# A change to a kernel

A Trainium2 kernel in raw Bass. Each change is traced through the code before it is run; then its result is given, and at the end why.

## The inputs

From the reference program:

~~~python
D_MODEL = 1024
BATCH = 1
SEQ = 256
DEPTH = 2
PLE_DIM = 256
NORM_EPS = 1e-6
MASK_VALUE = -1e30
SWA_Q_HEADS = 8
SWA_KV_HEADS = 2
SWA_HEAD_DIM = 64
SWA_WINDOW = 128
ROT_DIM = SWA_HEAD_DIM // 4
ROPE_THETA = 500000.0
GLA_HEADS = 4
GLA_DK = 64
GLA_DV = 128
GLA_GATE_RANK = 16
GLA_GATE_NORM = 16.0
GLA_CHUNK = 64
GDN_HEADS = 4
GDN_DK = 128
GDN_DV = 128
GDN_CONV = 4
GDN_CHUNK = 64
N_BRANCH = 3
N_GROUPS = 4
EXPERTS_PER_GROUP = 8
N_EXPERTS = N_GROUPS * EXPERTS_PER_GROUP
EXPERT_FF = 512
TOP_K = 2
MOE_BLOCK = 128
SWA_Q = SWA_Q_HEADS * SWA_HEAD_DIM
SWA_KV = SWA_KV_HEADS * SWA_HEAD_DIM
GLA_K = GLA_HEADS * GLA_DK
GLA_V = GLA_HEADS * GLA_DV
GDN_K = GDN_HEADS * GDN_DK
GDN_V = GDN_HEADS * GDN_DV
GDN_QKV = 2 * GDN_K + GDN_V
IN_SPLITS = (SWA_Q, SWA_KV, SWA_KV,
             GLA_K, GLA_K, GLA_V, GLA_GATE_RANK, GLA_V,
             GDN_QKV, GDN_HEADS, GDN_HEADS, GDN_V,
             N_BRANCH * D_MODEL)
IN_DIM = sum(IN_SPLITS)
~~~

The reference program's inputs, by name, type and shape:

~~~text
x: float32 [1, 256, 1024]
p: float32 [2, 1, 256, 256]
positions: int32 [1, 256]
attn_norm: float32 [2, 1024]
w_in: float32 [2, 1024, 7448]
q_norm: float32 [2, 64]
k_norm: float32 [2, 64]
sinks: float32 [2, 8]
gla_wa2: float32 [2, 16, 256]
gla_ba: float32 [2, 256]
gla_norm: float32 [2, 128]
gdn_conv: float32 [2, 4, 1536]
gdn_a_log: float32 [2, 4]
gdn_dt_bias: float32 [2, 4]
gdn_norm: float32 [2, 128]
w_br_a: float32 [2, 512, 1024]
w_br_b: float32 [2, 512, 1024]
w_br_c: float32 [2, 512, 1024]
w_o: float32 [2, 1024, 1024]
ffn_norm: float32 [2, 1024]
w_coarse: float32 [2, 1024, 4]
b_coarse: float32 [2, 4]
w_fine: float32 [2, 1024, 32]
b_fine: float32 [2, 32]
w_gate_e: float32 [2, 32, 1024, 512]
w_up_e: float32 [2, 32, 1024, 512]
w_down_e: float32 [2, 32, 512, 1024]
ple_norm: float32 [2, 1024]
w_ple_gate: float32 [2, 1024, 1024]
w_ple: float32 [2, 256, 1024]
~~~

## The kernel

This version passes the check below. Parts that the changes do not touch are left out, as marked.

~~~python
from contextlib import ExitStack
import numpy as np
import concourse.bass as bass
from concourse import mybir
F32 = mybir.dt.float32
I32 = mybir.dt.int32
ALU = mybir.AluOpType
ACT = mybir.ActivationFunctionType
AX = mybir.AxisListType
P = 128
D = 1024
SEQ = 256
T = SEQ // P
KT = D // P
EPS = 1e-6
BIG = 1e30
HEADS_A, KV_A, HD_A = 8, 2, 64
QK_A = (HEADS_A + KV_A) * HD_A
ROT = HD_A // 4
HALF = ROT // 2
H = 4
DK_B = 64
CHUNK = 64
RANK = 16
E = 32
GROUPS = 4
PER_GROUP = E // GROUPS
FF = 512
FT = FF // P
CAP = 32
TILES = P // CAP
FIRST_PASS = E // TILES
OVERFLOW = 16
UNITS = E + OVERFLOW
ROUNDS_LIMIT = FIRST_PASS + OVERFLOW // TILES
PLE = 256
SLOT = 8 * 520
C_AQ, C_AK, C_BQ, C_BK, C_BV, C_LR, C_BR = 0, 512, 768, 1024, 1280, 1792, 1808
C_CQKV, C_BETA, C_CG, C_GATE = 2320, 3856, 3864, 4376
STATIC = [
# ... lines 41 to 50 left out
 J_GA0, J_WA, J_GA1, J_WO0, J_WO1, J_ROUTER, J_PG0, J_PG1, J_PLE) = range(24)
BEFORE_MOE = J_ROUTER + 1
NS = len(STATIC)
# ... lines 54 to 56 left out
LEVELS = 6
FIRST_TABLES = ("ident", "eps", "eps4", "one")
# ... lines 59 to 82 left out
    at, off, parts = {}, 0, []
    for name, a in sorted(t.items(), key=lambda item: item[0] not in FIRST_TABLES):
        at[name] = (off, a.shape[1])
# ... lines 86 to 88 left out
TABLE_AT, TABLES = _tables()
FIRST_N = sum(TABLE_AT[name][1] for name in FIRST_TABLES)
INV_FREQ = np.float32(1.0) / np.float32(500000.0) ** (np.arange(0, ROT, 2, dtype=np.float32) / np.float32(ROT))
ROWS = {"qk_gain": QK_A, "gla_norm": 128, "gdn_norm": 128, "sinks": HEADS_A, "dt_bias": H, "a_log": H,
# ... lines 93 to 97 left out
ROW_N = _o
COLS = {"attn_norm": KT, "ffn_norm": KT, "ple_norm": KT, "conv": 48}
# ... lines 100 to 103 left out
COL_N = _o
class Signal:
    def __init__(self, sem, per):
        self.sem, self.per = sem, per
    def at(self, layer, k):
        return layer * self.per + k
def build(nc, a):
    with ExitStack() as ctx:
        _build(nc, a, ctx)
def _build(nc, a, ctx):
    L_N = a["x_layers"]
    def sb(name, shape, dt=F32):
        return ctx.enter_context(nc.sbuf_tensor(name, shape, dt))
    def signal(name, per=1):
        return Signal(ctx.enter_context(nc.semaphore(name)), per)
# ... lines 119 to 126 left out
    hT = sb("hT", [P, KT, SEQ])
# ... lines 128 to 130 left out
    work = sb("work", [P, 3 * SLOT + 16384])
    ps = ctx.enter_context(nc.psum_tensor("ps", [P, 8, 512], F32))
    class Arena:
        def __init__(self, ap):
            self.ap, self.off, self.size = ap, 0, ap.shape[1]
        def take(self, *dims, at=None):
            n = int(np.prod(dims))
            off = self.off if at is None else at
            if at is None:
                self.off += n
            assert off + n <= self.size, (off + n, self.size)
            v = self.ap[:, off:off + n]
            if len(dims) == 2:
                return v.rearrange("p (a b) -> p a b", a=dims[0])
            if len(dims) == 3:
                return v.rearrange("p (a b c) -> p a b c", a=dims[0], b=dims[1])
            return v
    A = Arena(work[:, 3 * SLOT:])
    scratch = Arena(work[:, 0:3 * SLOT])
    def table(name):
        o, n = TABLE_AT[name]
        return tab[:, o:o + n]
    def row(name):
        o, n = ROW_AT[name]
        return rows[:, o:o + n]
    def col(name):
        o, n = COL_AT[name]
        return cols[:, o:o + n]
    ident = table("ident")
    causal, after = table("causal"), table("after")
    ct = A.take(T, 1536)
    kT_c = A.take(4, SEQ)
    kbT_c = A.take(4, SEQ)
    qT_c = A.take(4, SEQ)
    qdT_c = A.take(4, SEQ)
    cg = A.take(T, 512)
    br = A.take(T, 512)
    bt = A.take(T, 1024)
    aq = A.take(T, 768)
    yT = A.take(4, SEQ)
    tmpA = A.take(T, 512)
    tmpk = scratch.take(T, 512)
    kg = scratch.take(T, 512)
    kd = scratch.take(T, 512)
    decT = scratch.take(T, 4, P)
    AT = scratch.take(T, 4, P)
    lower = scratch.take(T, 4, P)
    X = scratch.take(T, 4, P)
    XT = scratch.take(T, 4, P)
    Pm = scratch.take(T, 4, P)
    attG = scratch.take(T, 4, P)
# ... lines 182 to 189 left out
    def in_h(i):
        return h_flat[:, 512 * i:512 * (i + 1)].rearrange("p (t n) -> p t n", t=T)
    eb, enb, ea = in_h(0), in_h(1), in_h(2)
    qe, ke, kdb = eb, enb, ea
    Sb = scratch.take(3, 2, 256, at=4 * 1024)
    dum = scratch.take(2, 256, at=4 * 1024 + 1536)
    qeT = scratch.take(2, SEQ, at=6 * 1024)
    keT = scratch.take(2, SEQ, at=6 * 1024 + 512)
    attB = scratch.take(T, 4, P, at=8 * 1024)
    y_of = [scratch.take(T, 512, at=at) for at in (0, 7 * 1024, 0)]
    sq_of = [scratch.take(T, 512, at=at) for at in (1024, 2 * 1024)]
    merged = scratch.take(T, D, at=9 * 1024)
    kswap = scratch.take(T, P, at=11 * 1024)
    kTa = scratch.take(SEQ, at=11 * 1024 + 256)
    kTb = scratch.take(SEQ, at=11 * 1024 + 512)
    scores = A.take(HEADS_A, 3 * P, at=0)
    pT = A.take(24, P, at=3072)
    qT_a = qdT_c
    QUAD = TILES * 1024
    def in_slot(c):
        return work[:, c * QUAD:(c + 1) * QUAD].rearrange("p (j k n) -> p j k n", j=TILES, k=2)
    def down_slot(k):
        at = work[:, 4 * QUAD:5 * QUAD] if k == 0 else ring[:, k - 1, 0:QUAD]
        return at.rearrange("p (j n) -> p j n", j=TILES)
    M = Arena(work[:, 5 * QUAD:])
    sel = M.take(T, TILES, CAP)
    selw = M.take(T, TILES, CAP)
    selwT = M.take(SEQ)
    xgT = M.take(KT, P)
    sig = M.take(FF)
    act_h = M.take(FF)
    hgT = M.take(FT, P)
    ye = M.take(D)
    lg = M.take(T, 36)
    oh_g = M.take(T, GROUPS)
    msk_g = M.take(T, GROUPS)
    fm = M.take(T, E)
    tmpe = M.take(T, E)
# ... lines 228 to 234 left out
    more = M.take(E, SEQ // CAP - 1)
    over_n = M.take(E)
    cum_a = M.take(E)
    cum_b = M.take(E)
    over_total = M.take(1)
    over_rounds = M.take(1)
    quarter = M.take(4)
    unit_off = M.take(OVERFLOW)
    row_f = M.take(64)
    pin = M.take(T, PLE)
    pinT = act_h.rearrange("p (k n) -> p k n", k=2)
    gtmp = xgT.rearrange("p k n -> p (k n)").rearrange("p (t n) -> p t n", t=T)
    hT_flat = hT.rearrange("p k n -> p (k n)")
    unit_of = hT_flat[:, 0:OVERFLOW * E].rearrange("p (v e) -> p v e", v=OVERFLOW)
    unit_lo = hT_flat[:, OVERFLOW * E:2 * OVERFLOW * E].rearrange("p (v e) -> p v e", v=OVERFLOW)
    unit_x = hT_flat[:, 2 * OVERFLOW * E:4 * OVERFLOW * E].rearrange("p (t v e) -> p t v e", t=T, v=OVERFLOW)
    tbl = sb("tbl", [1, L_N * 64], I32)
    base_f = sb("base_f", [P, 1])
    so = [0]
    def sm(*dims):
        n = int(np.prod(dims))
        v = small[:, so[0]:so[0] + n]
        so[0] += n
        assert so[0] <= 512
        if len(dims) == 2:
            return v.rearrange("p (a b) -> p a b", a=dims[0])
        if len(dims) == 3:
            return v.rearrange("p (a b c) -> p a b c", a=dims[0], b=dims[1])
        return v
# ... lines 264 to 304 left out
    s_static_used = signal("static_chunk_used", NS)
# ... lines 306 to 355 left out
    s_gt_p = signal("merge_products", 9)
    s_gt_e = signal("merge_gate_tanhs", 12)
    s_mg = signal("merge_added", 12)
# ... lines 359 to 373 left out
    s_tra_p = signal("swa_transposed")
    s_tra = signal("swa_transposed_taken")
    s_sc_p = signal("scores_products", T)
    s_sc = signal("scores_masked", T)
    s_sx = signal("scores_centered")
    s_pe = signal("probs_ready")
    s_pt_p = signal("probs_transposed", 6)
    s_pt = signal("probs_taken", 6)
    s_pv = signal("pv_products", T)
    s_mT_p = signal("merged_transposed", 4)
    s_mT = signal("merged_taken", 4)
    s_wo = signal("wo_products", 2)
    s_x = signal("x_updated", 2 * T)
    s_rt = signal("router_exp_args", 2)
    s_rte = signal("router_exps", 2)
    s_ch = signal("chosen_ready")
    s_pos_p = signal("positions_summed")
    s_tbl = signal("rounds_planned")
    s_units = signal("overflow_units_planned")
    s_init = signal("moe_zeroed")
# ... lines 394 to 416 left out
    BEFORE, ROUNDS_AT, LAST = UNITS, UNITS + 1, UNITS + 2
    def plan(eng, L, at, lo, hi):
        return eng.value_load(tbl[0:1, bass.ds(L * 64 + at, 1)], min_val=lo, max_val=hi)
    block = ctx.enter_context(nc.Block())
    def slot_view(j):
        name, c0, n = STATIC[j]
        kt = {"w_br_a": 4, "w_br_b": 4, "w_br_c": 4, "w_ple": 2}.get(name, KT)
        return ring[:, j % 3, 0:kt * n].rearrange("p (k n) -> p k n", k=kt)
    def chunk_used(L, j):
        return L * NS + 3 + j + 1
    def slot_loaded(L, j):
        return 16 * (L * (NS // 3) + j // 3 + 1)
    @block.sync
    def _(sp):
        sp.dma_start(posi[:, :], a["positions"].rearrange("(t p) -> p t", p=P),
                     allow_slow_non_contiguous=True).then_inc(s_posi.sem, 16)
        sp.dma_start(x[:, :, :], a["x"].rearrange("(t p) d -> p t d", p=P)).then_inc(s_x0.sem, 16)
        sp.dma_start(tab[:, 0:FIRST_N], a["tables"][:, 0:FIRST_N]).then_inc(s_tab0.sem, 16)
        w_gate = a["w_gate_e"].rearrange("l e (p k) n -> (l e) p (k n)", k=KT)
        w_up = a["w_up_e"].rearrange("l e (p k) n -> (l e) p (k n)", k=KT)
        w_down = a["w_down_e"].rearrange("l e (p k) n -> (l e) p (k n)", k=FT)
        def one(ap, i):
            return ap[bass.ds(i, 1)]
        with sp.Fori(0, L_N) as L:
            sp.wait_ge(s_par_used.sem, s_par_used.at(L, 1))
            sp.dma_start(cols[:, :], one(a["cols"], L).rearrange("l p n -> (l p) n")).then_inc(s_par.sem, 16)
            sp.dma_start(rows[:, :], one(a["rows"], L).rearrange("l n -> (l n)").partition_broadcast(P)
                         ).then_inc(s_par.sem, 16)
            sp.dma_start(wa2[:, :], one(a["wa2"], L).rearrange("l k n -> (l k) n")).then_inc(s_par.sem, 16)
            def load_static(j):
                name, c0, n = STATIC[j]
                kt = slot_view(j).shape[1]
                src = one(a[name], L)[:, :, c0:c0 + n].rearrange("l (p k) n -> (l p) k n", k=kt)
                sp.dma_start(slot_view(j), src).then_inc(s_slot[j % 3].sem, 16)
            for j in range(BEFORE_MOE):
                if j != J_AQ:
                    sp.wait_ge(s_static_used.sem, chunk_used(L, j - 2 if j == J_BK else j - 3))
                load_static(j)
            def load_quarters(matrix, experts, c, place, signal_):
                for j in range(TILES):
                    src = one(matrix, experts[j])[:, :, c * 1024:(c + 1) * 1024].rearrange("l p n -> (l p) n")
                    sp.dma_start(place[:, j], src).then_inc(signal_.sem, 16)
            def in_place(c):
                return in_slot(c).rearrange("p j k n -> p j (k n)")
            def load_in(matrix, experts, c):
                load_quarters(matrix, experts, c, in_place(c), s_in[c])
            def load_down(experts, k):
                load_quarters(w_down, experts, k, down_slot(k), s_dn[k])
            first = [L * E + j for j in range(TILES)]
            sp.wait_ge(s_mT.sem, s_mT.at(L, 4))
            for c in range(4):
                load_in(w_gate, first, c)
            load_down(first, 0)
            for c in range(3):
                sp.wait_ge(s_static_used.sem, chunk_used(L, BEFORE_MOE + c - 3))
                load_down(first, c + 1)
            sp.wait_ge(s_tbl.sem, L + 1)
            base = plan(sp, L, BEFORE, 0, 4096)
            n_rounds = plan(sp, L, ROUNDS_AT, FIRST_PASS, ROUNDS_LIMIT)
            for c in range(4):
                sp.wait_ge(s_in_used.sem, 8 * base + (c + 1))
                if c == 3:
                    sp.wait_ge(s_units.sem, L + 1)
                load_in(w_up, first, c)
            with sp.Fori(0, n_rounds - 1) as g:
                prev = base + g
                experts = [L * E + plan(sp, L, 4 * g + (4 + j), 0, E - 1) for j in range(TILES)]
                for c in range(4):
                    sp.wait_ge(s_in_used.sem, 8 * prev + (c + 5))
                    load_in(w_gate, experts, c)
                for c in range(4):
                    sp.wait_ge(s_in_used.sem, 8 * prev + (c + 9))
                    load_in(w_up, experts, c)
                for k in range(FT):
                    sp.wait_ge(s_dn_used.sem, 4 * prev + (k + 1))
                    load_down(experts, k)
            last = plan(sp, L, LAST, FIRST_PASS - 1, 4096)
            for j in (J_PG0, J_PLE, J_PG1):
                sp.wait_ge(s_dn_used.sem, 4 * last + (j - J_PG0 + 2))
                load_static(j)
        for t in range(T):
            sp.wait_ge(s_pg.sem, 4 * L_N + 2 * t + 2)
            sp.dma_start(a["out"].rearrange("(t p) d -> p t d", p=P)[:, t, :], x[:, t, :]).then_inc(s_out.sem, 16)
        sp.wait_ge(s_out.sem, 16 * T)
    @block.gpsimd
    def _(pool):
# ... lines 503 to 506 left out
        with pool.Fori(0, L_N) as L:
            for l in range(LEVELS):
                for t in range(T):
# ... lines 510 to 515 left out
                    pool.tensor_tensor(lower[:, t], AT[:, t],
                                       table(f"level{l}").unsqueeze(1).broadcast_to([P, 4, P]),
                                       ALU.mult).then_inc(s_lv.sem, 1)
            pool.wait_ge(s_wo.sem, s_wo.at(L, 1))
            pool.dma_start(pin, a["p"][bass.ds(L, 1)].rearrange("l (t p) n -> p (l t) n", p=P)
                           ).then_inc(s_pin.sem, 16)
# ... lines 522 to 524 left out
    def _(pe):
        mm = nc.tensor.matmul
        tr = nc.tensor.transpose
# ... lines 528 to 532 left out
        with pe.Fori(0, L_N) as L:
            def h_block(t, k):
                return h[:, t, k * P:(k + 1) * P]
            def x_block(t, k):
                return x[:, t, k:D:KT]
            def transpose_tile(n, block, t):
                for q in range(2):
                    for k in range(4):
                        last = tr(ps[:, 4 + 2 * t + q, k * P:(k + 1) * P], block(t, 4 * q + k), ident)
                    last.then_inc(s_hTp.sem, 1)
            def token_major(j, t, bank, c0, n, at=0):
                w = slot_view(j)
                for k in range(w.shape[1]):
                    last = mm(ps[:, bank, at:at + n], hT[:, k, t * P:(t + 1) * P], w[:, k, c0:c0 + n],
                              start=(k == 0), stop=(k == w.shape[1] - 1))
                return last
            def need(j):
                pe.wait_ge(s_slot[j % 3].sem, slot_loaded(L, j))
# ... lines 551 to 554 left out
            def channel_group(g):
                need(J_CQ + g)
                w = slot_view(J_CQ + g)
                if g == 2:
                    pe.wait_ge(s_conv_y.sem, s_conv_y.at(L, 1))
                for m in range(4):
                    b = (0 if g % 2 == 0 else 6) + m // 2
                    for k in range(KT):
                        last = mm(ps[:, b, (m % 2) * SEQ:(m % 2 + 1) * SEQ], w[:, k, m * P:(m + 1) * P],
                                  hT[:, k, :], start=(k == 0), stop=(k == KT - 1))
                last.then_inc(s_static_used.sem, 1)
            def conv_transposes(g):
                pe.wait_ge(s_conv_s.sem, s_conv_s.at(L, g + 1))
                if g:
                    pe.wait_ge(s_ct.sem, s_ct.at(L, g))
                for t in range(T):
                    for m in range(4):
                        last = tr(ps[:, 2 + t, m * P:(m + 1) * P], conv_y[:, m, t * P:(t + 1) * P], ident)
                last.then_inc(s_ct_p.sem, 1)
# ... lines 574 to 612 left out
            def c_transposes(i, src, b, ready):
                ready()
                for t in range(T):
                    for hh in range(H):
                        last = tr(ps[:, b + t, hh * P:(hh + 1) * P], src[:, t, hh * P:(hh + 1) * P], ident)
                last.then_inc(s_trc_p.sem, 1)
            def k_ready():
                pe.wait_ge(s_kqn.sem, L + 1)
                pe.wait_ge(s_pj_act.sem, s_pj_act.at(L, 1))
                pe.wait_ge(s_G.sem, s_G.at(L, 2))
            c_transposes(0, ct[:, :, 512:1024], 6, k_ready)
            def kb_ready():
                pe.wait_ge(s_kb.sem, L + 1)
                pe.wait_ge(s_pj_dve.sem, s_pj_dve.at(L, 2))
# ... lines 627 to 630 left out
            def q_ready():
                pe.wait_ge(s_trc.sem, s_trc.at(L, 1))
# ... lines 633 to 647 left out
            def qd_ready():
                pe.wait_ge(s_qd.sem, L + 1)
            c_transposes(3, ct[:, :, 0:512], 6, qd_ready)
            units = [(J_BK, 0), (J_BK, 1), (J_AQ, 0), (J_AQ, 1)]
            def unit(i):
                j, t = units[i]
                if t == 0:
                    need(j)
                    pe.wait_ge(s_pj_act.sem, s_pj_act.at(L, 2 + i // 2))
                last = token_major(j, t, t, 0, 512)
                if t == 1:
                    last.then_inc(s_static_used.sem, 1)
# ... lines 660 to 730 left out
            def gla_state_product(n):
                t, r = n // 2, CHUNK * (n % 2)
                b = 1 - n % 2
                if n == 2:
                    pe.wait_ge(s_Sb.sem, s_Sb.at(L, 1))
                for g in range(2):
                    last = mm(ps[:, b, g * 256:(g + 1) * 256], kdb[r:r + CHUNK, t, g * P:(g + 1) * P],
                              bt[r:r + CHUNK, t, 512 + g * 256:512 + (g + 1) * 256], start=True, stop=True)
                last.then_inc(s_du_p.sem, 1)
# ... lines 740 to 763 left out
            def gla_products():
                pe.wait_ge(s_trb.sem, L + 1)
                for odd in range(2):
                    for t in range(T):
                        for g in range(2):
                            r = DK_B * odd
                            last = mm(ps[:, 4 + odd, (2 * t + g) * P:(2 * t + g + 1) * P],
                                      keT[r:r + DK_B, g, t * P:(t + 1) * P], qeT[r:r + DK_B, g, t * P:(t + 1) * P],
                                      start=True, stop=True)
                    last.then_inc(s_ab_p.sem, 1)
                gla_state_product(2)
# ... lines 775 to 788 left out
                            last = mm(out[:, g * 256:(g + 1) * 256], qeT[:, g, t * P + r:t * P + r + CHUNK],
                                      Sb[:, n - 1, g, :], start=False, stop=(g == 1), skip_group_check=True)
                last.then_inc(s_oc.sem, 1)
            def y_transposes(n):
                pe.wait_ge(s_y.sem, s_y.at(L, n + 1))
                for t in range(T):
                    for k in range(4):
                        last = tr(ps[:, 6 + t, k * P:(k + 1) * P], y_of[n][:, t, k:512:4], ident)
                last.then_inc(s_yT_p.sem, 1)
            def merge_gate(n, jg, t):
                if t == 0:
                    need(jg)
                if n:
                    pe.wait_ge(s_mg.sem, s_mg.at(L, 4 * n + t - 1))
                last = token_major(jg, t, t, 0, 512)
                if t == T - 1:
                    last.then_inc(s_static_used.sem, 1)
            def branch_product(t, f, jg):
                w = slot_view(jg + 1)
                for k in range(4):
                    last = mm(ps[:, 2 + t, :], yT[:, k, t * P:(t + 1) * P], w[:, k, f * 512:(f + 1) * 512],
                              start=(k == 0), stop=(k == 3))
                return last
            def merge_first(n, jg):
                need(jg + 1)
                pe.wait_ge(s_yT.sem, s_yT.at(L, n + 1))
                for t in range(T):
                    branch_product(t, 0, jg).then_inc(s_gt_p.sem, 1)
            def merge_second(n, jg):
                need(jg + 2)
                pe.wait_ge(s_mg.sem, s_mg.at(L, 4 * n + 1))
                token_major(jg + 2, 0, 0, 0, 512)
                branch_product(0, 1, jg).then_inc(s_gt_p.sem, 1)
                pe.wait_ge(s_mg.sem, s_mg.at(L, 4 * n + 2))
                branch_product(1, 1, jg).then_inc(s_static_used.sem, 1)
                token_major(jg + 2, 1, 1, 0, 512).then_inc(s_static_used.sem, 1)
            merge_gate(0, J_GC0, 0)
            merge_gate(0, J_GC0, 1)
            y_transposes(0)
            merge_first(0, J_GC0)
            merge_second(0, J_GC0)
            pe.wait_ge(s_ak.sem, L + 1)
            for t in range(T):
                for g in range(4):
                    tr(ps[:, 4 + t, g * P:(g + 1) * P], aq[:, t, g * P:(g + 1) * P], ident)
# ... lines 834 to 838 left out
            def score(hh, t, out):
                r = HD_A * (hh % 2)
                kv = hh // (HEADS_A // KV_A)
                keys = (kTa if kv == hh % 2 else kTb)[r:r + HD_A, 0:P * (t + 1)]
                return mm(out, qT_a[r:r + HD_A, hh // 2, t * P:(t + 1) * P], keys, start=True, stop=True)
# ... lines 844 to 867 left out
                    out = ps[:, 4 + 2 * t + hh // 4, (hh % 4) * P:(hh % 4 + 1) * P]
                    for kb in range(t + 1):
                        last = mm(out, pT[:, 3 * hh + (kb + 1 if t else 0), :], aq[:, kb, 640:768],
                                  start=(kb == 0), stop=(kb == t))
                last.then_inc(s_pv.sem, 1)
            y_transposes(2)
            merge_gate(2, J_GA0, 1)
            merge_first(2, J_GA0)
            merge_second(2, J_GA0)
            for t in range(T):
                pe.wait_ge(s_mg.sem, s_mg.at(L, 11 + t))
                for q in range(2):
                    for k in range(4):
                        last = tr(ps[:, 4 + 2 * t + q, k * P:(k + 1) * P], merged[:, t, 4 * q + k:D:KT], ident)
                    last.then_inc(s_mT_p.sem, 1)
            need(J_WO0)
            need(J_WO1)
            for t in range(T):
                pe.wait_ge(s_mT.sem, s_mT.at(L, 2 * t + 2))
                for f in range(2):
                    token_major(J_WO0 + f, t, 2 * f + t, 0, 512).then_inc((s_wo, s_static_used)[t].sem, 1)
                    if t == 1 and f == 0:
                        pe.wait_ge(s_x.sem, s_x.at(L, 1))
                        transpose_tile(1, x_block, 0)
            need(J_ROUTER)
            pe.wait_ge(s_hT.sem, s_hT.at(L, 6))
            token_major(J_ROUTER, 0, 4, 0, 36)
            pe.wait_ge(s_x.sem, s_x.at(L, 2))
            transpose_tile(1, x_block, 1)
            pe.wait_ge(s_hT.sem, s_hT.at(L, 8))
            token_major(J_ROUTER, 1, 5, 0, 36).then_inc(s_static_used.sem, 1)
            pe.wait_ge(s_init.sem, L + 1)
            for t in range(T):
# ... lines 901 to 909 left out
            def gather():
                for k in range(KT):
                    for t in range(T):
                        last = mm(ps[:, 4 + k // 4, (k % 4) * P:(k % 4 + 1) * P], h_block(t, k),
                                  sel[:, t].rearrange("p j s -> p (j s)"), start=(t == 0), stop=(t == T - 1))
                return last
            def scatter_tile(t):
                for f in range(2):
                    last = mm(ps[:, 2 * t + f, :], selwT[:, t * P:(t + 1) * P], ye[:, f * 512:(f + 1) * 512],
                              start=False, stop=False, skip_group_check=True)
                return last
            def expert_in(bank, fill):
                for c in range(4):
                    pe.wait_ge(s_in[c].sem, 64 * fill)
                    for k in range(2):
                        for j in range(TILES):
                            last = mm(ps[CAP * j:CAP * (j + 1), bank, :], xgT[:, 2 * c + k, CAP * j:CAP * (j + 1)],
                                      in_slot(c)[:, j, k, :], start=(c + k == 0), stop=(c == 3 and k == 1))
                    last.then_inc(s_in_used.sem, 1)
# ... lines 929 to 969 left out
            for t in range(T):
                scatter_tile(t).then_inc(s_acc.sem, 1)
            pe.wait_ge(s_x.sem, s_x.at(L, T + 1))
            transpose_tile(2, x_block, 0)
            w = slot_view(J_PLE)
# ... lines 975 to 997 left out
    def _(act):
        def fn(*args, **kw):
            return nc.scalar.activation(*args, **kw)
        eps, one = table("eps"), table("one")
        def table_of(function):
            fn(warm[:, 0:1], one, function)
# ... lines 1004 to 1010 left out
        with act.Fori(0, L_N) as L:
            def rms_of_x(n):
                for t in range(T):
                    if n == 0:
                        act.wait_ge(s_pg.sem, 4 * L + 2 * t + 2)
                    else:
                        act.wait_ge(s_x.sem, s_x.at(L, (n - 1) * T + t + 1))
                    fn(h[:, t, :], x[:, t, :], ACT.Square, accum_out=ss[:, t:t + 1])
                    act.drain()
                    if n < 2:
                        fn(rms[:, t:t + 1], ss[:, t:t + 1], ACT.Sqrt, scale=1.0 / D, bias=eps).then_inc(s_ss.sem, 1)
                    else:
                        fn(rms[:, t:t + 1], ss[:, t:t + 1], ACT.Sqrt, scale=4.0 / D, bias=table("eps4")
                           ).then_inc(s_ss.sem, 1)
# ... lines 1025 to 1057 left out
            def take_c(i, dst, b):
                act.wait_ge(s_trc_p.sem, s_trc_p.at(L, i + 1))
                for t in range(T):
                    last = fn(dst[:, :, t * P:(t + 1) * P], ps[:, b + t, :].rearrange("p (h n) -> p h n", h=H),
                              ACT.Copy)
                last.then_inc(s_trc.sem, 1)
# ... lines 1064 to 1073 left out
            fn(aq[:, :, 512:768], ps[:, 0:2, 0:256], ACT.Copy)
            fn(bt[:, :, 0:256], ps[:, 0:2, 256:512], ACT.Copy).then_inc(s_pj_act.sem, 1)
            take_c(3, qdT_c, 6)
            for l in range(1, LEVELS):
                for t in range(T):
                    act.wait_ge(s_P_p.sem, s_P_p.at(L, 2 * l + t + 1))
                    if l > 1:
                        act.wait_ge(s_D_p.sem, s_D_p.at(L, 2 * (l - 2) + t + 1))
                    fn(Pm[:, t], ps[:, 2 + t, :].rearrange("p (h n) -> p h n", h=H), ACT.Copy).then_inc(s_P.sem, 1)
                if l in (1, 3):
                    act.wait_ge(s_static_used.sem, chunk_used(L, J_BK + l // 2))
                    if l == 1:
                        last = fn(bt[:, :, 256:768], ps[:, 0:2, :], ACT.Copy)
# ... lines 1087 to 1091 left out
            act.drain()
            fn(zab, zab, ACT.Ln, bias=one).then_inc(s_la.sem, 1)
            for t in range(T):
                act.wait_ge(s_wu_p.sem, s_wu_p.at(L, t + 1))
                act.wait_ge(s_trc.sem, s_trc.at(L, 4))
                fn(wT[:, :, t * P:(t + 1) * P], ps[:, 2 + t, :].rearrange("p (h n) -> p h n", h=H), ACT.Copy)
                if t == 0:
                    act.wait_ge(s_vn.sem, s_vn.at(L, 1))
                fn(u[:, t, :], ps[:, 4 + t, :], ACT.Copy).then_inc(s_wu.sem, 1)
            act.wait_ge(s_b_p.sem, L + 1)
            fn(eb.rearrange("p t n -> p (t n)"), ps[:, 0, :], ACT.Exp)
# ... lines 1103 to 1106 left out
            fn(qeT.rearrange("p g n -> p (g n)"), ps[:, 4, :], ACT.Copy)
            fn(keT.rearrange("p g n -> p (g n)"), ps[:, 5, :], ACT.Copy).then_inc(s_trb.sem, 1)
            def take_yT(n):
                act.wait_ge(s_yT_p.sem, s_yT_p.at(L, n + 1))
                for t in range(T):
                    last = fn(yT[:, :, t * P:(t + 1) * P], ps[:, 6 + t, :].rearrange("p (k n) -> p k n", k=4), ACT.Copy)
                last.then_inc(s_yT.sem, 1)
            def o_norm(n):
                for t in range(T):
                    act.wait_ge(s_oc.sem, s_oc.at(L, 2 * n + t + 1))
                    for hh in range(H):
                        fn(sq_of[n][:, t, hh * P:(hh + 1) * P], ps[:, 2 + 2 * n + t, hh * P:(hh + 1) * P], ACT.Square,
                           accum_out=sso[:, n, t, hh:hh + 1])
                act.drain()
                fn(rmso[:, n], sso[:, n], ACT.Sqrt, scale=4.0 / P, bias=table("eps4")).then_inc(s_onr.sem, 1)
            table_of(ACT.Sqrt)
            o_norm(0)
            o_norm(1)
            take_yT(0)
            act.wait_ge(s_asq.sem, L + 1)
            fn(ssa, ssa, ACT.Sqrt, scale=1.0 / HD_A, bias=eps).then_inc(s_ar.sem, 1)
            def gate(i):
                if i % 4 < 3:
                    act.wait_ge(s_gt_p.sem, s_gt_p.at(L, 3 * (i // 4) + i % 4 + 1))
                else:
                    act.wait_ge(s_static_used.sem, chunk_used(L, J_GC1 + 3 * (i // 4)))
                if i >= 2:
                    act.wait_ge(s_mg.sem, s_mg.at(L, i - 1))
                fn(tmpA[:, i % 2, :], ps[:, i % 2, :], ACT.Tanh, scale=0.5).then_inc(s_gt_e.sem, 1)
            table_of(ACT.Tanh)
            for i in range(4):
# ... lines 1138 to 1141 left out
            fn(kTa, ps[:, 6, 0:256], ACT.Copy)
            fn(kTb, ps[:, 6, 256:512], ACT.Copy).then_inc(s_tra.sem, 1)
            take_yT(1)
            gate(4)
# ... lines 1146 to 1150 left out
            gate(7)
            for i in range(6):
                act.wait_ge(s_pt_p.sem, s_pt_p.at(L, i + 1))
                fn(pT[:, 4 * i:4 * i + 4, :], ps[:, 4 + i % 4, :].rearrange("p (k n) -> p k n", k=4), ACT.Copy
                   ).then_inc(s_pt.sem, 1)
            take_yT(2)
            for i in range(8, 12):
                gate(i)
            table_of(ACT.Sqrt)
            for q in range(4):
                act.wait_ge(s_mT_p.sem, s_mT_p.at(L, q + 1))
                t, half = divmod(q, 2)
                fn(hT[:, 4 * half:4 * half + 4, t * P:(t + 1) * P],
                   ps[:, 4 + q, :].rearrange("p (k n) -> p k n", k=4), ACT.Copy, scale=0.5).then_inc(s_mT.sem, 1)
            rms_of_x(1)
            for i in range(2):
                act.wait_ge(s_rt.sem, s_rt.at(L, i + 1))
                if i == 0:
                    last = fn(lg[:, :, 0:GROUPS], lg[:, :, 0:GROUPS], ACT.Exp)
                else:
                    last = fn(e2, e2, ACT.Exp)
                last.then_inc(s_rte.sem, 1)
            act.wait_ge(s_tbl.sem, L + 1)
# ... lines 1174 to 1177 left out
            with act.Fori(0, n_rounds) as g:
                gg = base + g
                act.wait_ge(s_in_used.sem, 8 * gg + 4)
                fn(sig, ps[:, 6, :], ACT.Tanh, scale=0.5).then_inc(s_sig.sem, 1)
                act.wait_ge(s_scat.sem, gg + 1)
                act.wait_ge(s_swT_p.sem, gg + 2)
                fn(selwT, ps[:, 6, 0:256], ACT.Copy).then_inc(s_swT.sem, 1)
                act.wait_ge(s_hg_p.sem, gg + 1)
                fn(hgT.rearrange("p k n -> p (k n)"), ps[:, 7, :], ACT.Copy).then_inc(s_hg.sem, 1)
                act.wait_ge(s_dn_used.sem, 4 * gg + 4)
                fn(ye.rearrange("p (f n) -> p f n", f=2), ps[:, 4:6, :], ACT.Copy).then_inc(s_ye.sem, 1)
            table_of(ACT.Sqrt)
            act.wait_ge(s_pl_p.sem, L + 1)
            fn(pinT.rearrange("p k n -> p (k n)"), ps[:, 6, :], ACT.Copy).then_inc(s_pl.sem, 1)
            rms_of_x(2)
            table_of(ACT.Tanh)
            act.wait_ge(s_rs.sem, L + 1)
            for i in range(4):
                if i < 3:
                    act.wait_ge(s_pg_p.sem, s_pg_p.at(L, i + 1))
                else:
                    act.wait_ge(s_static_used.sem, chunk_used(L, J_PLE))
                fn(gtmp[:, i % 2, :], ps[:, 2 * (i % 2), :], ACT.Tanh, scale=rstd[:, i // 2:i // 2 + 1]
                   ).then_inc(s_pg_e.sem, 1)
    @block.vector
    def _(dve):
        v = nc.vector
        tt, ts, stt = v.tensor_tensor, v.tensor_scalar, v.scalar_tensor_tensor
        def over(ap, shape):
            return ap.broadcast_to(shape)
# ... lines 1208 to 1245 left out
        with dve.Fori(0, L_N) as L:
            def reciprocal_rms(n):
                dve.wait_ge(s_ss.sem, s_ss.at(L, n * T + T))
                return v.reciprocal(rstd, rms)
            def normed(n, t):
                dve.wait_ge(s_ss.sem, s_ss.at(L, n * T + t + 1))
                v.reciprocal(rstd[:, t:t + 1], rms[:, t:t + 1])
                dve.drain()
                return ts(h[:, t, :].rearrange("p (k d) -> p k d", k=KT), x[:, t, :].rearrange("p (d k) -> p k d", k=KT),
                          rstd[:, t:t + 1], None, ALU.mult)
            def take_hT(n, gain, t):
                for q in (2 * t, 2 * t + 1):
                    half = q % 2
                    dve.wait_ge(s_hTp.sem, s_hTp.at(L, 4 * n + q + 1))
                    tt(hT[:, 4 * half:4 * half + 4, t * P:(t + 1) * P],
                       ps[:, 4 + q, :].rearrange("p (k n) -> p k n", k=4),
                       over(col(gain)[:, 4 * half:4 * half + 4].unsqueeze(2), [P, 4, P]), ALU.mult
                       ).then_inc(s_hT.sem, 1)
            def twice_gated(out, half_tanh, gated):
                return stt(out=out, in0=half_tanh, scalar=1.0, in1=gated, op0=ALU.add, op1=ALU.mult)
# ... lines 1266 to 1308 left out
            def heads(ap):
                return ap.rearrange("p t (h n) -> p t h n", n=P)
# ... lines 1311 to 1324 left out
            def by_head(out, in0, scale, **kw):
                return tt(heads(out), heads(in0), over(scale.unsqueeze(3), [P, T, H, P]), ALU.mult)
# ... lines 1327 to 1354 left out
            def heads_of(bank):
                return ps[:, bank, :].rearrange("p (h n) -> p h n", h=H)
            def gla_log_a():
                dve.wait_ge(s_z.sem, s_z.at(L, 1))
                v.tensor_copy(la.rearrange("p t n -> p (t n)"), ps[:, 0, :])
                dve.drain()
                stt(out=zab, in0=la, scalar=-1.0, in1=la, op0=ALU.mult, op1=ALU.max).then_inc(s_z.sem, 1)
# ... lines 1362 to 1377 left out
            def scan_v(n):
                t, r = n // 2, CHUNK * (n % 2)
                rs = slice(r, r + CHUNK)
                if n == 0:
                    dve.wait_ge(s_wu_p.sem, s_wu_p.at(L, 1))
                    v.tensor_copy(vnew[rs, t, :], ps[rs, 4, :]).then_inc(s_vn.sem, 1)
                else:
                    dve.wait_ge(s_ws.sem, s_ws.at(L, n))
                    tt(vnew[rs, t, :], u[rs, t, :], ps[rs, 6, :], ALU.subtract).then_inc(s_vn.sem, 1)
            def scan_S(n):
                t = n // 2
                dve.wait_ge(s_ds.sem, s_ds.at(L, n + 1))
                new = ps[:, 7, :].rearrange("p (h n) -> p h n", h=H)
                if n == 0:
                    v.tensor_copy(Sc, new).then_inc(s_S.sem, 1)
                else:
                    tt(Sc, Sc, over(expG[:, t, 2 + n % 2, :].unsqueeze(2), [P, H, P]), ALU.mult)
                    dve.drain()
                    tt(Sc, Sc, new, ALU.add).then_inc(s_S.sem, 1)
                dve.drain()
# ... lines 1398 to 1413 left out
            dve.wait_ge(s_la.sem, s_la.at(L, 1))
            stt(out=la, in0=la, scalar=0.0, in1=zab, op0=ALU.min, op1=ALU.subtract).then_inc(s_la.sem, 1)
            dve.wait_ge(s_la.sem, s_la.at(L, 2))
            ts(la, la, 1.0 / 16.0, None, ALU.mult).then_inc(s_lar.sem, 1)
# ... lines 1418 to 1422 left out
            tt(ke, bt[:, :, 256:512], enb, ALU.mult)
            tt(kdb, bt[:, :, 256:512], ea, ALU.mult).then_inc(s_qke.sem, 1)
            gla_state(0)
            scan_v(2)
# ... lines 1427 to 1434 left out
            gla_state(2)
            def head_norm(n, bank, gate, gain):
                y = y_of[n]
                tt(heads(gate), heads(gate), over(row(gain).unsqueeze(1).unsqueeze(1), [P, T, H, P]), ALU.mult)
                dve.wait_ge(s_onr.sem, s_onr.at(L, n + 1))
                v.reciprocal(rmso[:, n], rmso[:, n])
                dve.drain()
                by_head(y, ps[:, bank:bank + 2, :], rmso[:, n])
                dve.drain()
                tt(y, y, gate, ALU.mult).then_inc(s_y.sem, 1)
            def merge(i):
                f, t = (i % 4) // 2, i % 2
                e = tmpA[:, t, :]
                dve.wait_ge(s_gt_e.sem, s_gt_e.at(L, i + 1))
                dst = merged[:, t, f * 512:(f + 1) * 512]
                if i < 4:
                    twice_gated(dst, e, ps[:, 2 + t, :]).then_inc(s_mg.sem, 1)
                else:
                    twice_gated(e, e, ps[:, 2 + t, :])
                    dve.drain()
                    tt(dst, dst, e, ALU.add).then_inc(s_mg.sem, 1)
            head_norm(0, 2, cg, "gdn_norm")
            head_norm(1, 4, br, "gla_norm")
            qk = aq[:, :, 0:QK_A].rearrange("p t (h n) -> p t h n", n=HD_A)
# ... lines 1459 to 1526 left out
            for i in range(8, 12):
                merge(i)
            dve.drain()
            for t in range(T):
                for f in range(2):
                    if t == 0:
                        dve.wait_ge(s_wo.sem, s_wo.at(L, f + 1))
                    else:
                        dve.wait_ge(s_static_used.sem, chunk_used(L, J_WO0 + f))
                    last = tt(x[:, t, f * 512:(f + 1) * 512], x[:, t, f * 512:(f + 1) * 512], ps[:, 2 * f + t, :],
                              ALU.add)
                last.then_inc(s_x.sem, 1)
                take_hT(1, "ffn_norm", t)
                normed(1, t)
            dve.wait_ge(s_static_used.sem, chunk_used(L, J_ROUTER))
            for t in range(T):
                stt(out=lg[:, t, :], in0=ps[:, 4 + t, 0:36], scalar=rstd[:, t:t + 1], in1=row("b_router"),
                    op0=ALU.mult, op1=ALU.add)
            dve.drain()
            gl = lg[:, :, 0:GROUPS]
            v.tensor_reduce(gmx, gl, AX.X, ALU.max)
            dve.drain()
            def first_max(dst, vals, top, desc):
                for t in range(T):
                    stt(out=dst[:, t, :], in0=vals[:, t, :], scalar=top[:, t:t + 1], in1=desc, op0=ALU.is_equal,
                        op1=ALU.mult)
                dve.drain()
                v.tensor_reduce(pk, dst, AX.X, ALU.max)
                dve.drain()
                tt(dst, dst, over(pk.unsqueeze(2), [P, T, E]), ALU.is_equal)
                dve.drain()
# ... lines 1558 to 1587 left out
            dve.drain()
            def select(dst, g):
                for t in range(T):
                    last = tt(dst[:, t], over(uq[:, t, bass.ds(4 * g, TILES)].unsqueeze(2), [P, TILES, CAP]),
                              over(table("place").unsqueeze(1), [P, TILES, CAP]), ALU.is_equal)
                return last
# ... lines 1594 to 1615 left out
            def take_gathered():
                for half in range(2):
                    last = tt(xgT[:, 4 * half:4 * half + 4, :], ps[:, 4 + half, :].rearrange("p (k n) -> p k n", k=4),
                              over(col("ffn_norm")[:, 4 * half:4 * half + 4].unsqueeze(2), [P, 4, P]), ALU.mult)
                last.then_inc(s_xg.sem, 1)
# ... lines 1621 to 1649 left out
            def of_units(values):
                tt(unit_x, over(unit_of.unsqueeze(1), [P, T, OVERFLOW, E]),
                   over(values.unsqueeze(2), [P, T, OVERFLOW, E]), ALU.mult)
                dve.drain()
                v.tensor_reduce(values_of_units, unit_x, AX.X, ALU.add)
                dve.drain()
# ... lines 1656 to 1711 left out
def kernel(**inputs):
# ... lines 1713 to 1715 left out
    L = i["w_in"].shape[0]
    def by_feature(g):
        return g.reshape(L, P, -1)
    conv = i["gdn_conv"].transpose(0, 2, 1).reshape(L, 12, P, 4).transpose(0, 2, 1, 3).reshape(L, P, 48)
    arrays = {
# ... lines 1721 to 1726 left out
        "rows": np.concatenate([np.tile(i["q_norm"], (1, HEADS_A)), np.tile(i["k_norm"], (1, KV_A)), i["gla_norm"],
# ... lines 1728 to 1738 left out
    for name, v in arrays.items():
        v = np.ascontiguousarray(v)
        feed[f"in_{name}"] = v
        a[name] = nc.dram_tensor(f"in_{name}", v.shape, mybir.dt.from_np(v.dtype), kind="ExternalInput").ap()
    a["out"] = nc.dram_tensor("out_x", (SEQ, D), F32, kind="ExternalOutput").ap()
# ... lines 1744 to 1747 left out
~~~

## The check

Each version is built for the chip and then run in the instruction-level simulator with its race detector on. The run must end, and the outputs must be finite and agree with the reference within bounds. A version can fail by a data race, a semaphore race, a deadlock, NaN or inf, wrong values, a read of memory that it has not written, or a refusal by the build. The simulator fills memory that was never written with NaN and refuses most reads of bytes that still belong to an earlier tile.

## Change 1, to the kernel above

~~~diff
--- before.py
+++ after.py
@@ -165,10 +165,10 @@
     qdT_c = A.take(4, SEQ)
     cg = A.take(T, 512)
     br = A.take(T, 512)
-    bt = A.take(T, 1024)
     aq = A.take(T, 768)
     yT = A.take(4, SEQ)
     tmpA = A.take(T, 512)
+    bt = A.take(T, 1024)
     tmpk = scratch.take(T, 512)
     kg = scratch.take(T, 512)
     kd = scratch.take(T, 512)
@@ -198,7 +198,7 @@
     attB = scratch.take(T, 4, P, at=8 * 1024)
     y_of = [scratch.take(T, 512, at=at) for at in (0, 7 * 1024, 0)]
     sq_of = [scratch.take(T, 512, at=at) for at in (1024, 2 * 1024)]
-    merged = scratch.take(T, D, at=9 * 1024)
+    mergedT = bt.rearrange("p t n -> p (t n)").rearrange("p (k n) -> p k n", k=KT)
     kswap = scratch.take(T, P, at=11 * 1024)
     kTa = scratch.take(SEQ, at=11 * 1024 + 256)
     kTb = scratch.take(SEQ, at=11 * 1024 + 512)
@@ -380,8 +380,6 @@
     s_pt_p = signal("probs_transposed", 6)
     s_pt = signal("probs_taken", 6)
     s_pv = signal("pv_products", T)
-    s_mT_p = signal("merged_transposed", 4)
-    s_mT = signal("merged_taken", 4)
     s_wo = signal("wo_products", 2)
     s_x = signal("x_updated", 2 * T)
     s_rt = signal("router_exp_args", 2)
@@ -446,7 +444,11 @@
             def load_static(j):
                 name, c0, n = STATIC[j]
                 kt = slot_view(j).shape[1]
-                src = one(a[name], L)[:, :, c0:c0 + n].rearrange("l (p k) n -> (l p) k n", k=kt)
+                src = one(a[name], L)[:, :, c0:c0 + n]
+                if name == "w_o":
+                    src = src.rearrange("l (k p) n -> p (l k) n", p=P)
+                else:
+                    src = src.rearrange("l (p k) n -> (l p) k n", k=kt)
                 sp.dma_start(slot_view(j), src).then_inc(s_slot[j % 3].sem, 16)
             for j in range(BEFORE_MOE):
                 if j != J_AQ:
@@ -463,7 +465,7 @@
             def load_down(experts, k):
                 load_quarters(w_down, experts, k, down_slot(k), s_dn[k])
             first = [L * E + j for j in range(TILES)]
-            sp.wait_ge(s_mT.sem, s_mT.at(L, 4))
+            sp.wait_ge(s_mg.sem, s_mg.at(L, 12))
             for c in range(4):
                 load_in(w_gate, first, c)
             load_down(first, 0)
@@ -795,33 +797,43 @@
                     for k in range(4):
                         last = tr(ps[:, 6 + t, k * P:(k + 1) * P], y_of[n][:, t, k:512:4], ident)
                 last.then_inc(s_yT_p.sem, 1)
-            def merge_gate(n, jg, t):
-                if t == 0:
+            def gate_product(j, i):
+                w = slot_view(j)
+                for b in range(2):
+                    c0 = (2 * i + b) * P
+                    for k in range(KT):
+                        last = mm(ps[:, i, b * SEQ:(b + 1) * SEQ], w[:, k, c0:c0 + P], hT[:, k, :],
+                                  start=(k == 0), stop=(k == KT - 1))
+                return last
+            def merge_gate(n, jg, i):
+                if i == 0:
                     need(jg)
                 if n:
-                    pe.wait_ge(s_mg.sem, s_mg.at(L, 4 * n + t - 1))
-                last = token_major(jg, t, t, 0, 512)
-                if t == T - 1:
+                    pe.wait_ge(s_mg.sem, s_mg.at(L, 4 * n + i - 1))
+                last = gate_product(jg, i)
+                if i == 1:
                     last.then_inc(s_static_used.sem, 1)
-            def branch_product(t, f, jg):
+            def branch_product(i, half, jg):
                 w = slot_view(jg + 1)
-                for k in range(4):
-                    last = mm(ps[:, 2 + t, :], yT[:, k, t * P:(t + 1) * P], w[:, k, f * 512:(f + 1) * 512],
-                              start=(k == 0), stop=(k == 3))
+                for b in range(2):
+                    c0 = (4 * half + 2 * i + b) * P
+                    for k in range(4):
+                        last = mm(ps[:, 2 + i, b * SEQ:(b + 1) * SEQ], w[:, k, c0:c0 + P], yT[:, k, :],
+                                  start=(k == 0), stop=(k == 3))
                 return last
             def merge_first(n, jg):
                 need(jg + 1)
                 pe.wait_ge(s_yT.sem, s_yT.at(L, n + 1))
-                for t in range(T):
-                    branch_product(t, 0, jg).then_inc(s_gt_p.sem, 1)
+                for i in range(2):
+                    branch_product(i, 0, jg).then_inc(s_gt_p.sem, 1)
             def merge_second(n, jg):
                 need(jg + 2)
                 pe.wait_ge(s_mg.sem, s_mg.at(L, 4 * n + 1))
-                token_major(jg + 2, 0, 0, 0, 512)
+                gate_product(jg + 2, 0)
                 branch_product(0, 1, jg).then_inc(s_gt_p.sem, 1)
                 pe.wait_ge(s_mg.sem, s_mg.at(L, 4 * n + 2))
                 branch_product(1, 1, jg).then_inc(s_static_used.sem, 1)
-                token_major(jg + 2, 1, 1, 0, 512).then_inc(s_static_used.sem, 1)
+                gate_product(jg + 2, 1).then_inc(s_static_used.sem, 1)
             merge_gate(0, J_GC0, 0)
             merge_gate(0, J_GC0, 1)
             y_transposes(0)
@@ -874,21 +886,24 @@
             merge_gate(2, J_GA0, 1)
             merge_first(2, J_GA0)
             merge_second(2, J_GA0)
-            for t in range(T):
-                pe.wait_ge(s_mg.sem, s_mg.at(L, 11 + t))
-                for q in range(2):
-                    for k in range(4):
-                        last = tr(ps[:, 4 + 2 * t + q, k * P:(k + 1) * P], merged[:, t, 4 * q + k:D:KT], ident)
-                    last.then_inc(s_mT_p.sem, 1)
             need(J_WO0)
             need(J_WO1)
-            for t in range(T):
-                pe.wait_ge(s_mT.sem, s_mT.at(L, 2 * t + 2))
+            def wo_product(t, f, bank, ks):
+                w = slot_view(J_WO0 + f)
+                for k in ks:
+                    last = mm(ps[:, bank, :], mergedT[:, k, t * P:(t + 1) * P], w[:, k, :],
+                              start=(k == 0), stop=(k == KT - 1))
+                return last
+            for ready, ks in ((10, range(4)), (11, range(4, 6)), (12, range(6, KT))):
+                pe.wait_ge(s_mg.sem, s_mg.at(L, ready))
                 for f in range(2):
-                    token_major(J_WO0 + f, t, 2 * f + t, 0, 512).then_inc((s_wo, s_static_used)[t].sem, 1)
-                    if t == 1 and f == 0:
-                        pe.wait_ge(s_x.sem, s_x.at(L, 1))
-                        transpose_tile(1, x_block, 0)
+                    last = wo_product(0, f, 4 + f, ks)
+                    if ready == 12:
+                        last.then_inc(s_wo.sem, 1)
+            wo_product(1, 0, 1, range(KT)).then_inc(s_static_used.sem, 1)
+            pe.wait_ge(s_x.sem, s_x.at(L, 1))
+            transpose_tile(1, x_block, 0)
+            wo_product(1, 1, 3, range(KT)).then_inc(s_static_used.sem, 1)
             need(J_ROUTER)
             pe.wait_ge(s_hT.sem, s_hT.at(L, 6))
             token_major(J_ROUTER, 0, 4, 0, 36)
@@ -1157,11 +1172,6 @@
             for i in range(8, 12):
                 gate(i)
             table_of(ACT.Sqrt)
-            for q in range(4):
-                act.wait_ge(s_mT_p.sem, s_mT_p.at(L, q + 1))
-                t, half = divmod(q, 2)
-                fn(hT[:, 4 * half:4 * half + 4, t * P:(t + 1) * P],
-                   ps[:, 4 + q, :].rearrange("p (k n) -> p k n", k=4), ACT.Copy, scale=0.5).then_inc(s_mT.sem, 1)
             rms_of_x(1)
             for i in range(2):
                 act.wait_ge(s_rt.sem, s_rt.at(L, i + 1))
@@ -1443,10 +1453,10 @@
                 dve.drain()
                 tt(y, y, gate, ALU.mult).then_inc(s_y.sem, 1)
             def merge(i):
-                f, t = (i % 4) // 2, i % 2
+                t = i % 2
                 e = tmpA[:, t, :]
                 dve.wait_ge(s_gt_e.sem, s_gt_e.at(L, i + 1))
-                dst = merged[:, t, f * 512:(f + 1) * 512]
+                dst = mergedT[:, 2 * (i % 4):2 * (i % 4) + 2, :].rearrange("p k n -> p (k n)")
                 if i < 4:
                     twice_gated(dst, e, ps[:, 2 + t, :]).then_inc(s_mg.sem, 1)
                 else:
@@ -1533,8 +1543,8 @@
                         dve.wait_ge(s_wo.sem, s_wo.at(L, f + 1))
                     else:
                         dve.wait_ge(s_static_used.sem, chunk_used(L, J_WO0 + f))
-                    last = tt(x[:, t, f * 512:(f + 1) * 512], x[:, t, f * 512:(f + 1) * 512], ps[:, 2 * f + t, :],
-                              ALU.add)
+                    xs = x[:, t, f * 512:(f + 1) * 512]
+                    last = stt(out=xs, in0=ps[:, (4 + f, 1 + 2 * f)[t], :], scalar=0.5, in1=xs, op0=ALU.mult, op1=ALU.add)
                 last.then_inc(s_x.sem, 1)
                 take_hT(1, "ffn_norm", t)
                 normed(1, t)
~~~

### Trace

1. The hunks, in order.
- `bt` is taken after `tmpA` in arena A, so `aq`, `yT`, `tmpA` and `bt` all move.
- `merged` (scratch, 9*1024) goes. `mergedT`, 8 blocks of 256 columns, is a view of `bt`.
- Semaphores `s_mT_p` and `s_mT` go.
- `load_static` reads `w_o` as `(k p)` instead of `(p k)`.
- SP's first expert load waits on `s_mg` 12 instead of `s_mT` 4.
- Gate and branch products become feature-major: banks 0/1 and 2/3, two 256-column halves each.
- Merged transposes go. `wo_product` uses banks 4, 5 for t=0 and banks 1, 3 for t=1.
- ACT's four copies into `hT` go.
- `merge` writes `mergedT`.
- The x update becomes `stt` with 0.5 from the new banks.

2. Does the feature mapping agree? Gate i of the first chunk takes c0=(2i+b)*128, giving blocks 0,1 and 2,3; the second chunk gives 4,5 and 6,7. `branch_product` adds 4*half. `merge(i)` writes blocks 2*(i%4) and the next: 0/1, 2/3, 4/5, 6/7. Columns inside a block are the 256 tokens. `w_o` as `(k p)` puts feature k*128+p at partition p, which matches. Axes l and k merge, since the l stride 1024*1024 equals 8*128*1024. The 0.5 once applied by ACT is now in the `stt`. Values hold.

3. Accumulation flags. `gate_product` finishes half 0 before half 1 starts in the same bank. The second `start` clears bits but not data, as the Trainium skill's PSUM page states, and half 0 is complete. The `wo_product(0, f)` groups are interleaved over k ranges 0-3, 4-5 and 6-7, but bank 4 and bank 5 are separate zero regions. This is sound.

4. Is each k range ready? Wait 10 covers merges 8 and 9, which write blocks 0-3 for the last time. Wait 11 covers blocks 4,5, and wait 12 covers 6,7. All three match.

5. Banks. Banks 4-7 held the pv results; `y_transposes(2)` waits for `s_y` 3, after they were normed. Bank 1 held gate 11, read by ACT before `s_gt_e`, then merge 11, then `s_mg` 12. Bank 3 was read by merge 11 itself. `transpose_tile(1, x_block, 0)` rewrites 4 and 5 only after `s_x` 1, when DVE has read them. DVE reads bank 4 at `s_wo` 1 while PE writes 5, then reads 5 while PE writes 1. The `stt` has one PSUM input and an SBUF output, which is legal.

6. Is old `bt` data still wanted when `merge(0)` writes? `merge` follows `head_norm(1, 4, br, ...)`, which waits for `s_onr` 2. ACT gives that after both `s_oc` waits of branch 1, and PE in order has then finished the GLA output. The extra state products are left out in part, but their output products follow them. This closes on the printed lines.

7. SP's new wait. The transposes and copies of `merged` once kept the scratch alive until `s_mT` 4. The loads fill work 0..20480. A starts at 3*4160=12480, so only A offsets below 8000 are hit. By `s_mg` 12 the `pT` reads are over, `y_of` has been transposed and `cg` used. `mergedT` lies higher (next step). The loads miss it.

8. Addresses in A after the change: ct 0-3072, kT_c to 4096, kbT_c to 5120, qT_c to 6144, qdT_c to 7168, cg to 8192, br to 9216, aq to 10752, yT to 11776, tmpA to 12800, bt 12800-14848 of 16384. In `work`, bt and `mergedT` are 25280..27328. Under the old order bt was at 21696..23744.

9. Arena M starts at 5*4096=20480 in the same `work`. sel to 20736, selw 20992, selwT 21248, xgT 22272, sig 22784, act_h 23296, hgT 23808, ye 24832, lg 24904, oh_g 24912, msk_g 24920, fm 24984, tmpe 25048. Then lines 228-234 are left out; call their size X. Then more 224, over_n 32, cum_a 32, cum_b 32, 1, 1, 4, 16, 64: sum 406. So `pin` starts at 25454+X and covers 512 columns. Does it meet `mergedT`? It does for every X below 1874. Seven lines among neighbours of 64 columns (`fm`, `tmpe`) make a total near 1874 unlikely, though X is not printed.

10. When is `pin` written? Pool runs `pool.wait_ge(s_wo.sem, s_wo.at(L, 1))` and then `pool.dma_start(pin, ...)`. No hunk touches this. For L=0 the threshold is 1. Before the change, the operand of the w_o products was `hT`, outside `work`, and the old `merged` had been fully transposed by then, so the first s_wo meant nothing in that range was wanted.

11. Now s_wo reaches 1 at `wo_product(0, 0, 4, range(6, 8))`. PE still has to issue `wo_product(0, 1, 5, range(6, 8))`, then `wo_product(1, 0, 1, range(KT))`, wait for `s_x` 1, and issue `wo_product(1, 1, 3, range(KT))`. The last two read `mergedT[:, k, 128:256]` for all k. Take X=300: pin covers 25754..26266, offsets 474..986 of `mergedT`, hence part of block 1 (its t=1 half), all of block 2 and most of block 3. Other X below the bound shift the blocks, but a 512-wide range always meets some t=1 half until it leaves the buffer near the very end.

12. Does anything order the DMA write after those reads? Pool's only printed gate is s_wo 1; a wait on one product says nothing of later products. The reads do not wait on `s_pin` in the printed lines either. The DMA and the PE reads are unordered, at L=0 and every layer. Even a late landing leaves the pair unordered for the race detector.

13. Other M writes in the window. DVE writes `lg` after `chunk_used(L, J_ROUTER)`, past all w_o products, and lg is below 25280 anyway. The `hT` writes by `take_hT(1)` follow `s_hTp`, after the gate products in PE order. `s_static_used` still advances WO0 then WO1. ACT's `rms_of_x(1)` writes `h` behind `s_x`. None of these adds a fault.

14. Weighing. The arithmetic, banks and counts hold. The remaining fault is `pin`'s DMA, released by the first w_o product of tile 0, over bytes of `mergedT` that tile 1's products still read. It depends only on X staying under 1874. Wrong values could follow, but the detector should report the pair first. Forecast: a data race on SBUF.

Verdict before the run: it fails with a data race (chance of passing: 10 in 100).

### Result

The version failed with a data race.

~~~text
RaceCondition: Single-core race (core 0)
WRITE(work) without proper synchronization with prior op READ(work) which is PE instruction #973, but this WRITE is only synchronized with PE instructions through #968. The current op is SDMA packets on SWDGE queue 0 (qPoolDynamic) engines 0,1,2,3,4,5,6,7,8,9,10,11,12,13,14,15 (#1 on engine 0).
Prior Instruction I-2004 :  PE Matmult out=[dt.float32@ps_set+512:[[4096, 128], [1, 512]]] in=[dt.float32@ring_set+1024:[[12480, 128], [1, 512]], dt.float32@work_set+25920:[[28864, 128], [1, 128]]] start_tensor_calc=False stop_tensor_calc=False tile_size=(128, 128) tile_position=(0, 0) 
Current Instruction I-768 :  PL DMACopy out=[dt.float32@work_set+25950:[[28864, 128], [256, 2], [1, 256]], R64[Pool_bcreg0_lo:Pool_bcreg0_hi]] in=[dt.float32@in_p_set:R[Pool_tmp_766][[256, 128], [32768, 2], [1, 256]], R64[Pool_bcreg0_lo:Pool_bcreg0_hi]] queue=qPoolDynamic mode=Copy oob_is_err=True cce_op=AluOpType.bypass single_packet=False ant_dge_precooked=False  update:S[ple_input_loaded]+=16
~~~

## Trying a fix

Steps 9 to 12 found this. `pin` at `work` 25950 gives X=496. PE #973 writes `ps` 512, bank 1, and reads 25920: block 2, tile 1. Pool is synchronized only through #968. Its DMA must wait for `J_WO1`'s last product, which ends every `mergedT` read.

~~~diff
--- before.py
+++ after.py
@@ -519,5 +519,5 @@
                                        table(f"level{l}").unsqueeze(1).broadcast_to([P, 4, P]),
                                        ALU.mult).then_inc(s_lv.sem, 1)
-            pool.wait_ge(s_wo.sem, s_wo.at(L, 1))
+            pool.wait_ge(s_static_used.sem, chunk_used(L, J_WO1))
             pool.dma_start(pin, a["p"][bass.ds(L, 1)].rearrange("l (t p) n -> p (l t) n", p=P)
                            ).then_inc(s_pin.sem, 16)
~~~

`chunk_used(L, J_WO1)` is reached by `wo_product(1, 1, 3, range(KT))`, the last reader of `mergedT`, and PE finishes matmuls in order. Those products need nothing from Pool's load, so no cycle arises, and no count changes. The wait on `s_mg` 12 in PE also puts the merges first. The remaining risk is a second overlap: small M tiles, some in left-out lines, now lie over `mergedT`, and an early write to one would race. Their printed neighbours are written after the router. Chance of passing: 84 in 100.

The patched version passed the check.

The pass confirms the wait at `J_WO1`; the patched version was not run on a chip. It cures the fault, giving up the overlap of the load with the later w_o products. The cause's "must wait" is too strong: taking `bt` before `aq` again also keeps `mergedT` clear of `pin`. "Their printed neighbours are written after the router" is shown for `lg` alone; for `fm` and `tmpe` it is a guess at left-out lines.

## Why change 1 failed

The rule is the message's: a write needs synchronization with the prior read of the same bytes. Before the change, the w_o operand was `hT`, outside `work`, and the views then under `pin`, `yT` and `tmpA` at 25280..27328, were finished with before the first w_o product.

A chip could be harmed. The Trainium skill's architecture page calls unsynchronized concurrent access to the same memory a real hazard, and `p` values landing early would enter tile 1's products (not run).

The trace in hindsight. The trace's forecast was right. Steps 9 to 12 decided it: the `pin` address as 25454+X, the unchanged `s_wo` gate, and tile 1's later reads of `mergedT`.

The bound of step 9 is 27328 − 25454 = 1874, and X came out well under it. Step 11's trial X=300 was only an example; the real range covers offsets 670..1182 of `mergedT`: part of block 2, all of block 3 and part of block 4.

Step 9 rested on left-out lines and a guess that X was small; the result settles it. Step 6 rested partly on left-out state products; the pass of the patched version supports its closing, as it does the bank and value checks of steps 2 to 5.

To carry over. When a buffer is moved within an arena that other views share, or becomes the operand of a later stage, compute its new range against every view of that memory. For each overlapping writer that may run once the operand is written, check that its write is ordered after the last read of the operand's overlapped bytes, and not merely after the first product that uses the operand.
